# One encoder layer: pooled, attention and recurrent branches, then gated feed-forward

A Trainium2 kernel in Tile, and a series of changes to it. Each change is traced through the code, then its result is given.

The kernel normalises 512 tokens of width 1024, transposes them on TensorE into `hT`, and streams weight chunks through a list of jobs that project into the recurrent, attention and pooling branches, merge them through sigmoid gates, and then run a gated feed-forward part and a final norm. Weights and activations are split into a high and a low `F32R` half, and a weight product, as in `cols_mm` and `product`, is summed from three matmul terms in PSUM. Part of the gate and feed-forward products use block sums and differences of weights and activations (`PairChunk.add`, `Forms.make`) to save multiplications. PSUM is handed out by `bank` as two `tp`, three `mm` and three `rc` slots. Data dependences and slot releases are tracked from the traced accesses, while `tc.issue_after` and `behind` add same-engine ordering edges, and `pipe.run` interleaves the generator streams.

## The inputs

The reference program's inputs, by name, type and shape:

~~~text
x: float32 [1, 512, 1024]
norm1_g: float32 [1, 1024]
w_in: float32 [1, 1024, 7680]
pool_w: float32 [1, 4, 128, 128]
pool_scale: float32 [1, 512]
lam_q1: float32 [1, 64]
lam_k1: float32 [1, 64]
lam_q2: float32 [1, 64]
lam_k2: float32 [1, 64]
diff_norm_g: float32 [1, 128]
hgrn_lb: float32 [2, 1, 512]
hgrn_norm_g: float32 [1, 128]
w_up_pool: float32 [1, 512, 1024]
w_up_attn: float32 [1, 512, 1024]
w_up_rec: float32 [1, 512, 1024]
w_out: float32 [1, 1024, 1024]
norm2_g: float32 [1, 1024]
w_ffn_in: float32 [1, 1024, 5632]
w_ffn_out: float32 [1, 2816, 1024]
final_norm_g: float32 [1024]
~~~

## The kernel

This version passes the check below. Parts that the changes do not touch are left out, as marked.

~~~python
from contextlib import ExitStack, contextmanager
from itertools import islice
import numpy as np
import concourse.bass as bass
import concourse.tile as tile
from concourse import mybir
from concourse.masks import make_identity
from concourse._compat import with_exitstack
F32 = mybir.dt.float32
F32R = mybir.dt.float32r
U8 = mybir.dt.uint8
AF = mybir.ActivationFunctionType
ALU = mybir.AluOpType
PSUM = bass.MemoryType.PSUM
P = 128
S = 512
D = 1024
NB = S // P
KT = D // P
HEADS = 4
FFN = 2816
FT = FFN // P
EPS = 1e-6
WINDOWS = (2, 4, 8, 16)
LEVELS = (1, 2, 4, 8, 16, 32, 64)
OFF = {n: 512 * i for i, n in enumerate(("u", "aq", "ak", "av", "rq", "rf", "rb", "ri", "rg"))}
GATE0 = 9 * 512
def strided(t, offset, dims):
    return bass.AP(tensor=t.tensor, offset=t.offset + offset, ap=[list(t.ap[0])] + [list(d) for d in dims])
# ... lines 30 to 33 left out
    def mark(self, name):
        self.events[name] = self.t
    def run(self, streams):
        live = [[g, 0.0, None, None] for g in streams]
        small = False
        while live:
            for s in live:
                if s[2] is not None and s[2][1] in self.events:
                    s[1] = max(s[1], self.events[s[2][1]] + s[2][2])
                    s[2] = None
            free = [s for s in live if s[2] is None]
            assert free, [s[2] for s in live]
            small |= sum(s[3] is not None and s[1] <= self.t for s in free) > 1
            now = [s for s in free if s[1] + (0.0 if small else s[3] or 0.0) <= self.t]
            s = min(now, key=lambda s: (s[0] is streams[-1], bool(s[3]))) if now else None
            if s is None:
                s = min(free, key=lambda s: s[1] + (s[3] or 0.0))
                self.t = max(self.t, s[1])
            small = s[3] is not None
            try:
                y = next(s[0])
            except StopIteration:
                live = [o for o in live if o is not s]
                continue
            s[1] = self.t
            s[3] = None
            if y is not None and y[0] == "w":
                s[1] = self.t + y[1]
                s[3] = y[2] if len(y) > 2 else None
            elif y is not None:
                s[2] = y
@with_exitstack
def encoder_kernel(ctx: ExitStack, tc: tile.TileContext, x, norm1_g, w_in, pool_w, pool_scale,
# ... lines 67 to 72 left out
    def pool(name, bufs=1, **kw):
        return tc.tile_pool(name=name, bufs=bufs, **kw)
# ... lines 75 to 81 left out
    def transpose(out_, in_, idn):
        tc.keep_in_program_order(nc.tensor.transpose(out_, in_, idn))
        pipe.t += 0.108
    def pad(where, nbytes, name):
        where.tile([P, nbytes // 4], F32, name=name, bufs=1)
# ... lines 87 to 92 left out
    def bank(name, shape=(P, 512)):
        return psum.tile(list(shape), F32, name=name, bufs=2 if name == "tp" else 3)
    x2d = x[0]
    xblk = x2d.rearrange("(b p) d -> b p d", p=P)
    warm = const.tile([P, 1], F32, name="warm")
    nc.vector.memset(warm, 0.0)
    warmed = nc.scalar.activation(out=warm, in_=warm, func=AF.Exp).ins
    ident = const.tile([P, P], F32, name="ident")
    make_identity(nc, ident)
    fixed = const.tile([P, 2], F32, name="fixed")
# ... lines 103 to 105 left out
    mhalf = const.tile([P, 8], F32, name="mhalf")
    nc.vector.memset(mhalf, -0.5)
    masks = const.tile([P, len(LEVELS), P], U8, name="masks")
    vcol = const.tile([P, 14], F32, name="vcol")
    gain_a = const.tile([P, 1], F32, name="gain_a")
    lb = const.tile([P, 8], F32, name="lb")
    om = const.tile([P, 8], F32, name="om")
    nlam = const.tile([P, 1], F32, name="nlam")
    pscale = vcol[:, 0:4]
    gain_r = vcol[:, 13:14]
    def pow_mhalf(dst, src):
        return nc.gpsimd.tensor_tensor(out=dst, in0=src, in1=mhalf[:, :src.shape[1]], op=ALU.pow).ins
    def rsqrt_eps(dst, mean):
        ms = small.tile([P, 8], F32, name="ms")[:, :mean.shape[1]]
# ... lines 120 to 122 left out
    LAST, FF = {}, {}
    class Chunk:
        def __init__(self, src, a, b, where=None):
            self.src, self.a, self.b, self.raw, self.left, self.where = src, a, b, None, 0, where
        def ready(self):
            return self.where is None or self.where in LAST
        def load(self):
            self.raw = (LAST[self.where] if self.where else wraw).tile([P, self.a, self.b], F32, name="raw")
            return nc.sync.dma_start(out=self.raw, in_=self.src).ins
    class Part:
        def __init__(self, chunk, view, a, b, wpool=None, skip=0):
            self.chunk, self.view, self.a, self.b, self.wpool, self.skip = chunk, view, a, b, wpool, skip
            chunk.left += 1
        def ready(self):
            return True
        def split(self):
            self.hi, self.lo = split_w(self.view(self.chunk.raw), self.a, self.b, self.wpool, self.skip)
            self.chunk.left -= 1
    def split_w(view, a, b, wpool=None, skip=0):
        n, k = a * b, skip // 4
        hi, lo = ((wpool or wsp).tile([P, n if wpool else 1088], F32R, name=name)[:, k:k + n]
                  .rearrange("p (a b) -> p a b", a=a) for name in ("whi", "wlo"))
        nc.scalar.copy(out=hi, in_=view)
        LAST["wlo"] = nc.vector.tensor_tensor(out=lo, in0=view, in1=hi.bitcast(F32), op=ALU.subtract).ins
        return hi, lo
    class Jobs:
# ... lines 149 to 153 left out
        limit = 3
        def add(self, parts, body):
            self.jobs.append((parts, body))
            for p in parts:
                if p not in self.parts:
                    self.parts.append(p)
                if p.chunk not in self.chunks:
                    self.chunks.append(p.chunk)
# ... lines 162 to 177 left out
        def stream(self, n):
            for parts, body in islice(self.jobs, self.i, self.i + n):
                self.i += 1
                self.pump(parts)
                yield from body(*parts)
                later = [p for ps, _ in self.jobs[self.i:self.i + 1] for p in ps]
                self.held -= sum(1 for p in parts if p not in later and not p.wpool)
                self.pump()
    jobs = Jobs()
    class PairChunk:
# ... lines 188 to 190 left out
        def ready(self):
            return self.where is None or self.where in LAST
        def load(self):
            self.raw = (LAST[self.where] if self.where else wraw).tile([P, 2, KT, P], F32, name="raw")
            self.sums = None
            for c, src in enumerate(self.srcs):
                last = nc.sync.dma_start(out=self.raw[:, c], in_=src).ins
            return last
        def add(self, where=None, after=((), ())):
            half = KT // 2 * P
            sums = self.sums = (LAST["ws"].tile([P, 4, half], F32, name="sums", bufs=1)
                                if where is None else FF["hid0"][:, where:where + 4, :])
            w11, w12 = strided(self.raw, 0, [[1, half]]), strided(self.raw, half, [[1, half]])
            with behind(after[0]):
                nc.vector.tensor_tensor(out=strided(sums, 0, [[2 * half, 2], [1, half]]),
                                        in0=strided(self.raw, 0, [[3 * half, 2], [1, half]]),
                                        in1=strided(self.raw, 2 * half, [[0, 2], [1, half]]), op=ALU.add)
            with behind(after[1]):
                nc.vector.tensor_tensor(out=sums[:, 3], in0=sums[:, 2], in1=w11, op=ALU.add)
                nc.vector.tensor_tensor(out=sums[:, 1], in0=sums[:, 3], in1=w12, op=ALU.add)
    @contextmanager
    def behind(after):
        with ExitStack() as st:
            for i in after:
                st.enter_context(tc.issue_after(i))
            yield
    class PairPart:
        wpool = None
        def __init__(self, chunk, which, skip):
            self.chunk, self.which, self.skip = chunk, which, skip
            chunk.left += 1
# ... lines 222 to 228 left out
        def sums_and_split(self):
            k = KT // 2
            if self.which in (1, 2):
# ... lines 232 to 234 left out
                hi = LAST["ws"].tile([P, 2, k * P], F32R, name="shi")
                nc.scalar.copy(out=hi, in_=view)
                lo = LAST["ws"].tile([P, 2, k * P], F32R, name="slo")
# ... lines 238 to 246 left out
            self.chunk.left -= 1
    def pair_parts(name, src1, src2, after=(None,) * 4, skip=0):
        ch = PairChunk(src1, src2)
        ch.name = name
        ch.after = after
        return [PairPart(ch, i, skip) for i in range(4)]
    def product(ps, part, n, r, start):
        terms = [(part.hi, r[0]), (part.hi, r[1]), (part.lo, r[0])]
        for i, (w, m) in enumerate(terms):
            for k in range(KT // 2):
                mm(ps, w[:, n, k, :], m[:, k, :], start and i == 0 and k == 0,
                   i == 2 and k == KT // 2 - 1, True)
                if k % 2:
                    yield
    class Forms:
        def __init__(self, hT):
            h, t = KT // 2, S // 2
            blocks = {n: tuple(x[:, a * h:a * h + h, b * t:b * t + t] for x in hT)
                      for n, a, b in (("r11", 0, 0), ("r12", 0, 1), ("r21", 1, 0), ("r22", 1, 1))}
            self.__dict__.update(blocks)
        def make(self, pool_, full, v):
            h, t = KT // 2, S // 2
            pad(pool_, 192, "forms_a")
            hi = pool_.tile([P, 4, h, t], F32R, name="fhi")
            lo = pool_.tile([P, 4, h, t], F32R, name="flo")
            f = {n: full[:, a * h:a * h + h, b * t:b * t + t]
                 for n, a, b in (("r11", 0, 0), ("r12", 0, 1), ("r21", 1, 0), ("r22", 1, 1))}
            v = [v[:, 6 - 2 * i:8 - 2 * i].rearrange("p a (b t) -> p (a b) t", t=t) for i in range(4)]
            order = ("d", "n2", "n1", "n4")
            last = [None]
            def dve(form, **kw):
                with tc.issue_after(last[0]) if last[0] else ExitStack():
                    last[0] = form(**kw).ins
            def done(i):
                on_act = nc.scalar.copy(out=hi[:, i], in_=v[i]).ins
                setattr(self, order[i], (hi[:, i], lo[:, i]))
                dve(tt, out=lo[:, i], in0=v[i], in1=hi[:, i].bitcast(F32), op=ALU.subtract)
                return on_act, last[0]
            tt, stt = nc.vector.tensor_tensor, nc.vector.scalar_tensor_tensor
            for c in (slice(0, P), slice(P, t)):
                r11, r12, r22, v0, v1, v2 = (x[:, :, c] for x in (f["r11"], f["r12"], f["r22"], *v[:3]))
                dve(tt, out=v0, in0=r22, in1=r12, op=ALU.subtract)
                last[0] = LAST["hT_lo"] if c.start == 0 else last[0]
                dve(stt, out=v1, in0=v0, scalar=-1.0, in1=r11, op0=ALU.mult, op1=ALU.subtract)
                dve(tt, out=v2, in0=r11, in1=r12, op=ALU.subtract)
            done(1)
            FF["forms_mid"] = done(2)
            dve(stt, out=v[3], in0=v[1], scalar=-1.0, in1=f["r21"], op0=ALU.mult, op1=ALU.subtract)
            done(0)
            FF["forms_end"] = done(3)
    class SplitForms(Forms):
        def stream(self, pool_, work):
            h, t = KT // 2, S // 2
            hi = pool_.tile([P, 4, h, t], F32R, name="ghi")
            lo = pool_.tile([P, 4, h, t], F32R, name="glo")
            tt, stt = nc.vector.tensor_tensor, nc.vector.scalar_tensor_tensor
            step = ("w", 1.25)
            def total(n):
                v = work.tile([P, h, t], F32, name="gsum")
# ... lines 306 to 334 left out
            parts(3, "n4", n4)
    def col_parts(w, nk, c0, ncols, step=None):
        v = w.rearrange("(kt p) c -> p kt c", p=P)
        step = step or 2048 // nk
        per = 1024 // nk
        for c in range(c0, c0 + ncols, step):
            n = min(step, c0 + ncols - c)
            ch = Chunk(v[:, :, c:c + n], nk, n)
            for j in range(0, n, per):
                yield Part(ch, lambda raw, j=j: raw[:, :, j:j + per], nk, per)
    def row_parts(w, kt0, nk, c0, wpool=None):
        v = w.rearrange("(kt p) c -> p kt c", p=P)
        for k in range(kt0, kt0 + nk, 4):
            n = min(4, kt0 + nk - k)
            ch = Chunk(v[:, k:k + n, c0:c0 + 512], n, 512)
            for j in range(0, n, 2):
                yield Part(ch, lambda raw, j=j: raw[:, j:j + 2, :], 2, 512, wpool)
    def quarter_parts(w, c0, n, where=None, skip=0):
        v = w.rearrange("(kt p) c -> p kt c", p=P)
        for c in range(0, n, 256):
            ch = Chunk(v[:, :, c0 + c:c0 + c + 256], KT, 256, where if c else None)
            yield slice(c, c + 256), [Part(ch, lambda raw, j=j: raw[:, j:j + 4, :], 4, 256, None, skip)
                                       for j in (0, 4)]
    def cols_mm(ps, part, r, nk, sub=0, lo_col=0, n=512, r_lo_last=False):
        c = slice(lo_col, lo_col + n)
        ws = slice(sub * P, sub * P + P)
        terms = [(part.hi, r[0]), (part.hi, r[1]), (part.lo, r[0])]
        if r_lo_last:
            terms[1:] = terms[:0:-1]
        for i, (w, m) in enumerate(terms):
            for k in range(nk):
                mm(ps[:, c], w[:, k, ws], m[:, k, c], i == 0 and k == 0, i == 2 and k == nk - 1)
                if k % 2:
                    yield
# ... lines 369 to 376 left out
    def norm_rows(src, g_b, work, after=None):
        sq = work.tile([P, D], F32, name="hrow")
        ss = small.tile([P, 1], F32, name="ss")
        with tc.issue_after(after) if after is not None else ExitStack():
            on_act = nc.scalar.activation(out=sq, in_=src, func=AF.Square, scale=D ** -0.5, accum_out=ss).ins
        rstd = small.tile([P, 1], F32, name="rstd")
        rsqrt_eps(rstd, ss)
        h = work.tile([P, D], F32, name="hrow")
        for half in range(2):
            cs = slice(half * 512, half * 512 + 512)
            on_dve = nc.vector.scalar_tensor_tensor(out=h[:, cs], in0=src[:, cs], scalar=rstd, in1=g_b[:, cs],
                                                    op0=ALU.mult, op1=ALU.mult).ins
        return h, on_dve, on_act
    def rows_T(h, hT, b, half, after=None, where="tp", full=None):
        hi, lo = hT
        pt = bank(where, (P, 4, P))
        for j in range(4):
            c = half * 4 + j
            transpose(pt[:, j, :], h[:, c * P:(c + 1) * P], ident)
        ks = slice(half * 4, half * 4 + 4)
        bs = slice(b * P, (b + 1) * P)
        on_act = nc.scalar.copy(out=hi[:, ks, bs], in_=pt).ins
        if full is not None:
            nc.scalar.copy(out=full[:, ks, bs], in_=pt)
        with tc.issue_after(after) if after is not None else ExitStack():
            LAST["hT_lo"] = nc.vector.tensor_tensor(out=lo[:, ks, bs], in0=pt, in1=hi[:, ks, bs].bitcast(F32),
                                                    op=ALU.subtract).ins
        LAST["hT_hi"] = on_act
        return on_act
# ... lines 406 to 408 left out
    GATE = {}
    stY = ExitStack()
    def y_arena(stack, name):
        return stack.enter_context(pool(name, side="right")).tile([P, 4160], F32R, name="y_arena")
# ... lines 413 to 415 left out
    hT = (hTp.tile([P, KT, S], F32R, name="hT_hi"), hTp.tile([P, KT, S], F32R, name="hT_lo"))
# ... lines 417 to 423 left out
    g_b = xg.tile([P, D], F32, name="g1b")
    vecs = xg.tile([14, P], F32, name="vecs")
    g_rows = xg.tile([KT, P], F32, name="g1r")
# ... lines 427 to 430 left out
    for b in range(NB):
        t = xp.tile([P, D], F32, name="xin")
# ... lines 433 to 437 left out
        if b >= 1:
            c = OFF[("rq", "rf", "rb")[b - 1]]
            t = xraw.tile([P, KT, P], F32, name="raw0")
# ... lines 441 to 447 left out
    lam4 = xg.tile([P, 4, 64], F32, name="lam4")
    for i, l in enumerate((lam_q1, lam_k1, lam_q2, lam_k2)):
        nc.sync.dma_start(out=lam4[:, i, :], in_=l.broadcast_to([P, 64]))
    maskf = xg.tile([P, len(LEVELS), P], F32, name="maskf")
    nc.sync.dma_start(out=maskf, in_=c_masks)
    def busy(n):
        ps = bank("mm")
        for _ in range(n):
            mm(ps[:, 0:P], ident, ident, True, True)
    busy(6)
    gt = bank("tp")
    transpose(gt[:, 0:KT], g_rows, ident[0:KT, 0:KT])
    busy(1)
    g_cols = xg.tile([P, KT], F32, name="g1c")
    nc.vector.tensor_copy(out=g_cols, in_=gt[:, 0:KT])
    for half in range(2):
        gt = bank("rc", (P, 4, P))
        for j in range(4):
            transpose(gt[:, j, :], g_cols[:, half * 4 + j:half * 4 + j + 1].to_broadcast([P, P]), ident)
        (nc.scalar.copy if half else nc.vector.tensor_copy)(
            out=g_b[:, half * 512:half * 512 + 512], in_=gt.rearrange("p a b -> p (a b)"))
    probe = xg.tile([P, 1024], F32R, name="probe")
    nc.scalar.copy(out=probe, in_=ident.rearrange("p (o c) -> p o c", o=1).to_broadcast([P, 8, P]))
    ps = bank("mm")
    for _ in range(11):
        mm(ps[:, 0:256], probe[:, 32:32 + P], probe[:, 0:256], True, True)
    class First:
        wpool = None
    first = []
    def first_split(after, lo_after=None):
        f = First()
        with behind((after,) if lo_after is None else (after, lo_after)):
            f.hi, f.lo = split_w(first_raw[len(first)], KT, P, None, 64)
        first.append(f)
    h01 = [norm_rows(xt[b], g_b, xw) for b in range(2)]
    on_act = []
    for b in range(2):
        where = ("tp", "rc")[b]
        after = h01[1][1] if b == 0 else LAST["wlo"]
        rows_T(h01[b][0], hT, b, 0, after, where)
        on_act.append(rows_T(h01[b][0], hT, b, 1, after, where))
        if b == 0:
            first_split(h01[1][2], LAST["hT_lo"])
    h23 = [norm_rows(xt[b], g_b, xw, on_act[1])[0] for b in range(2, 4)]
    first_split(on_act[1])
    first_split(on_act[1])
    jobs.held = 3
    def small_vectors():
        vt = bank("tp")
        transpose(vt[:, 0:14], vecs, ident[0:14, 0:14])
        nc.vector.tensor_copy(out=vcol, in_=vt[:, 0:14])
        nc.vector.tensor_scalar(out=gain_a, in0=vcol[:, 12:13], scalar1=1.0 - (0.8 - 0.6), scalar2=None, op0=ALU.mult)
        raw_lb = vcol[:, 4:12]
        sm = xg.tile([P, 8], F32, name="sm")
        rs = xg.tile([P, 8], F32, name="rs")
        nc.vector.tensor_tensor(out=sm, in0=raw_lb, in1=raw_lb, op=ALU.subtract)
        nc.scalar.activation(out=sm, in_=sm, func=AF.Exp)
        nc.vector.reciprocal(out=rs, in_=sm)
        nc.vector.tensor_tensor(out=sm, in0=sm, in1=rs, op=ALU.mult)
        nc.vector.tensor_tensor(out=lb, in0=sm, in1=sm, op=ALU.subtract)
        nc.vector.tensor_scalar(out=om, in0=lb, scalar1=-1.0, scalar2=1.0, op0=ALU.mult, op1=ALU.add)
        lsum = xg.tile([P, 2], F32, name="lsum")
        ltmp = xg.tile([P, 64], F32, name="ltmp")
        for i in range(2):
            nc.vector.tensor_tensor_reduce(out=ltmp, in0=lam4[:, 2 * i, :], in1=lam4[:, 2 * i + 1, :], scale=1.0,
                                           scalar=0.0, op0=ALU.mult, op1=ALU.add, accum_out=lsum[:, i:i + 1])
        nc.scalar.activation(out=lsum, in_=lsum, func=AF.Exp)
        nc.vector.tensor_tensor(out=nlam, in0=lsum[:, 1:2], in1=lsum[:, 0:1], op=ALU.subtract)
        nc.vector.tensor_scalar(out=nlam, in0=nlam, scalar1=0.8 - 0.6, scalar2=None, op0=ALU.subtract)
    ps0 = [bank("mm") for _ in range(3)]
    for i in range(3):
        for n, _ in enumerate(cols_mm(ps0[i], first[i], hT, KT, 0, 0, 256, i == 0)):
            if (i, n) in ((1, 5), (2, 5)):
                b = 1 + i
                rows_T(h23[b - 2], hT, b, 0)
                rows_T(h23[b - 2], hT, b, 1)
    with tc.issue_after(LAST["hT_lo"]):
        small_vectors()
        nc.vector.tensor_copy(out=masks, in_=maskf)
    st0.close()
    def head_norm(o_ps, tmp, gain, r0=None, bufs=2, slack=0.0):
        og = tmp.tile([P, S], F32, name="og", bufs=bufs)
        sq = tmp.tile([P, S], F32, name="sqo", bufs=bufs)
        nc.scalar.activation(out=sq, in_=o_ps, func=AF.Square)
        nc.scalar.activation(out=og, in_=o_ps, func=AF.Copy, scale=gain)
        yield ("w", 1.3, slack)
        sp = bank("tp")
        for b in range(NB):
            mm(sp[:, b:b + 1], sq[:, b * P:(b + 1) * P], onesD, True, True)
        r = small.tile([P, NB], F32, name="rso")
        if r0 is None:
            rsqrt_eps(r, sp[:, 0:NB])
        else:
            m = small.tile([P, NB], F32, name="mo")
# ... lines 542 to 551 left out
    def new_y(yp):
        return yp.tile([P, 4, S], F32R, name="y_hi"), yp.tile([P, 4, S], F32R, name="y_lo")
    class Merged:
        def __init__(self):
            self.halves = []
        def grow(self, pool_):
            self.halves.append(pool_.tile([P, 4, S], F32, name="merged"))
# ... lines 559 to 563 left out
    PAD = 8
    def gate_tile():
        return gp.tile([P, S + 2 * PAD], F32, name="gate")
    def gate_job(idx, dt, extra=None, after=None):
        def body(part):
            if after:
                yield ("e", after, 0.0)
            ps = bank("mm")
            yield from cols_mm(ps, part, hT, KT)
            sg = GATE[extra].tile([P, S], F32, name="gate2") if extra else gate_tile()[:, 0:S]
            nc.scalar.activation(out=sg, in_=ps, func=AF.Sigmoid)
            gate_sb[idx, dt] = sg
        return body
    def gate_pair_bodies(idx, dt):
        c = {}
        def sigmoid(out_, in_, scale=1.0):
            nc.scalar.activation(out=out_, in_=in_, func=AF.Sigmoid, scale=scale)
        def first(part):
            f = LAST["gforms"]
            c["x"], c["zy"] = bank("mm")[:, 0:256], bank("rc")
# ... lines 584 to 595 left out
        def third(part):
            f = LAST["gforms"]
            yield from product(c["x"], part, 0, f.d, False)
            nc.vector.tensor_tensor(out=c["b"][:, 256:], in0=c["x"], in1=c["b"][:, 256:], op=ALU.add)
            yield from product(c["y"], part, 1, f.r22, False)
            nc.vector.tensor_tensor(out=c["a"], in0=c["a"], in1=c["zy"], op=ALU.add)
# ... lines 602 to 606 left out
        return first, second, third, fourth
    def up_job(idx, dt, y, first, last_hl):
        def body(part):
            ps = bank("mm")
            yield from cols_mm(ps, part, y(), 4, dt % 2)
            if part.skip and dt % 2:
                mm(bank("tp"), part.lo[:, 3, P:2 * P], y()[0][:, 3, :], True, True)
            sg = gate_sb.pop((idx, dt))
            if first:
                nc.vector.tensor_tensor(out=merged[:, dt, :], in0=ps, in1=sg, op=ALU.mult)
                return
            nc.vector.tensor_tensor(out=sg, in0=ps, in1=sg, op=ALU.mult)
            total = sg if last_hl else merged[:, dt, :]
            nc.vector.tensor_tensor(out=total, in0=merged[:, dt, :], in1=sg, op=ALU.add)
            if last_hl:
                hi, lo = last_hl()
                nc.scalar.copy(out=hi[:, dt, :], in_=total)
                nc.vector.tensor_tensor(out=lo[:, dt, :], in0=total, in1=hi[:, dt, :].bitcast(F32),
                                        op=ALU.subtract)
        return body
    class Branch:
        def __init__(self, idx, y, w_up, first=False, last_hl=None):
            self.idx, self.y, self.first, self.last_hl = idx, y, first, last_hl
            self.gates = col_parts(w_in2, KT, GATE0 + idx * D, D)
            self.ups = col_parts(w_up[0], 4, 0, D)
        def add_gates(self, dts, extra=None, after=None):
            for dt in dts:
                jobs.add([next(self.gates)], gate_job(self.idx, dt, extra, after))
# ... lines 635 to 654 left out
    v_rec = rv.tile([P, NB, 512], F32, name="v_rec")
    def front_tiles(h):
        fronts[h] = (rh.tile([P, 4, S], F32, name="kq", bufs=3),
                     rh.tile([P, 2, S], F32, name="f", bufs=3), rh.tile([P, S], F32, name="q", bufs=3))
# ... lines 659 to 677 left out
    def front_job(h, i):
        def body(part):
            if i == 0:
                if h >= 3:
                    yield ("e", f"O{h - 3}", 0.0)
                front_tiles(h)
            ps = bank("mm")
            yield from cols_mm(ps, part, hT, KT)
            front_evac(h, i, ps)
            if i == 2:
                mark(f"F{h}")
        return body
    def values_job(cs, evac, last):
        def body(*parts):
            for b in range(NB):
                ps = bank("mm")[:, 0:256]
                yield from rows_mm(ps, hT, slice(b * P, (b + 1) * P), parts, 4)
                evac(b, cs, ps)
            if last:
                mark(last)
        return body
    def v_rec_evac(b, cs, ps):
        nc.scalar.copy(out=v_rec[:, b, cs], in_=ps)
    def rec_gate_job(h):
        def body(part):
            ps = bank("mm")
            yield from cols_mm(ps, part, hT, KT)
            sg = rh.tile([P, S], F32, name="sg", bufs=3)
            nc.scalar.activation(out=sg, in_=ps, func=AF.Sigmoid)
            nc.vector.tensor_tensor(out=sg, in0=ps, in1=sg, op=ALU.mult)
            sgs[h] = sg
            mark(f"G{h}")
        return body
    def rec_scan(h):
# ... lines 712 to 715 left out
        kd = rh.tile([P, S], F32, name="kc", bufs=3)
        pyr = rh.tile([P, 2, S], F32, name="pyr", bufs=3)
        pt = rh.tile([P, NB, P], F32, name="pt", bufs=3)
        kT = rh.tile([P, 6, P], F32, name="kT", bufs=3)
# ... lines 720 to 722 left out
        def key_copy(n):
            kc = rh.tile([P, S], F32, name="kc", bufs=3)
# ... lines 725 to 776 left out
        st = rh.tile([P, 6, P], F32, name="st", bufs=2)
# ... lines 778 to 813 left out
    def add_rec_gate(h):
        jobs.add([next(cols["rg"])], rec_gate_job(h))
# ... lines 816 to 819 left out
    add_rec_gate(0)
    for i, (cs, parts) in enumerate(vparts):
        jobs.add(parts, values_job(cs, v_rec_evac, "V" if i else None))
    add_rec_gate(1)
    add_front(3)
    add_rec_gate(2)
    add_rec_gate(3)
    br_rec.add_gates(range(4))
    att = {}
    ATT = {}
    cols.update({n: col_parts(w_in2, KT, OFF[n], 512, P) for n in ("aq", "ak")})
    def first_query_job(part):
        ATT["aq0"] = bank("mm")
        yield from cols_mm(ATT["aq0"], part, hT, KT)
    jobs.add([next(cols["aq"])], first_query_job)
    n_rec = len(jobs.jobs)
    def att_front_job(h, what):
        top, bot = slice(0, 64), slice(64, 128)
        def body(part=None):
            if what == "aq":
                if h >= 2:
                    yield ("e", f"QK{h - 2}", 0.0)
                att[h] = {n: ATT["ah"].tile([P, S], F32R, name=n) for n in ("q0", "q1", "k0", "k1", "l0", "l1")}
            t = att[h]
            if part is None:
                ps = ATT["aq0"]
            else:
                ps = bank("mm")
                yield from cols_mm(ps, part, hT, KT)
            if what == "aq":
                for n, own, other in (("q0", top, bot), ("q1", bot, top)):
                    nc.scalar.activation(out=t[n][own, :], in_=ps[own, :], func=AF.Copy, scale=-0.125)
                    nc.vector.scalar_tensor_tensor(out=t[n][other, :], in0=ps[own, :], scalar=-0.125,
                                                   in1=t[n][own, :].bitcast(F32), op0=ALU.mult, op1=ALU.subtract)
                return
            for n, l, own, other in (("k0", "l0", top, bot), ("k1", "l1", bot, top)):
                nc.scalar.copy(out=t[n][own, :], in_=ps[own, :])
                nc.scalar.copy(out=t[n][other, :], in_=ps[own, :])
                nc.vector.tensor_tensor(out=t[l][own, :], in0=ps[own, :], in1=t[n][own, :].bitcast(F32),
                                        op=ALU.subtract)
                nc.scalar.copy(out=t[l][other, :], in_=t[l][own, :].bitcast(F32))
            mark(f"AF{h}")
        return body
    def v_att_evac(b, cs, ps):
        vh, vl = ATT["v"]
        nc.scalar.copy(out=vh[:, b, cs], in_=ps)
        nc.vector.tensor_tensor(out=vl[:, b, cs], in0=ps, in1=vh[:, b, cs].bitcast(F32), op=ALU.subtract)
    def att_head(h):
# ... lines 868 to 872 left out
        strip = ATT["strip"].tile([P, 896], F32, name="strip")
        nc.sync.dma_start(out=strip, in_=c_dist[h])
        zz = at.tile([P, NB, 2], F32, name="zz")
        rr = at.tile([P, NB], F32, name="rr")
        probs = {}
        def scores(i):
            bs = slice(i * P, (i + 1) * P)
            mx = small.tile([P, 2], F32, name="mx")
            ex = []
            for c in range(2):
# ... lines 883 to 885 left out
                s = at.tile([P, S], F32, name=f"s{c}")
# ... lines 887 to 891 left out
            co = small.tile([P, 2], F32, name="co")
# ... lines 893 to 932 left out
        nc.scalar.copy(out=y_attn[0][:, h, :], in_=og)
        nc.vector.tensor_tensor(out=y_attn[1][:, h, :], in0=og, in1=y_attn[0][:, h, :].bitcast(F32),
                                op=ALU.subtract)
    def add_att(h):
        for n in ("aq", "ak"):
            jobs.add([next(cols[n])] if (h, n) != (0, "aq") else [], att_front_job(h, n))
    add_att(0)
    add_att(1)
    aparts = list(quarter_parts(w_in2, OFF["av"], 512, None, 192))
    for i, (cs, parts) in enumerate(aparts):
        jobs.add(parts, values_job(cs, v_att_evac, "VA" if i else None))
    add_att(2)
    br_rec.add_ups(range(0, 2))
    add_att(3)
    POOL = {}
    def pool_job(g):
        def body(part):
            ps = bank("mm")
            yield from cols_mm(ps, part, hT, KT)
            u = POOL[g] = gate_tile()
            nc.vector.memset(u[:, 0:PAD], 0.0)
            nc.vector.memset(u[:, PAD + S:], 0.0)
            nc.scalar.copy(out=u[:, PAD:PAD + S], in_=ps)
            mark(f"U{g}")
# ... lines 957 to 965 left out
    def pool_windows():
        stt = nc.vector.scalar_tensor_tensor
        for g, win in enumerate(WINDOWS):
# ... lines 969 to 972 left out
            while m < win:
                a, c = (-1, 0) if m == 1 else (-(m // 2), m // 2)
                nlo, nhi = lo_t - a, hi_t - c
                nxt = POOL["t"].tile([P, S + 2 * PAD], F32, name="win")
# ... lines 977 to 988 left out
    def pool_mix():
# ... lines 990 to 992 left out
        for g in range(4):
            yield ("w", 4.0)
            d = POOL[g][:, PAD:PAD + S]
            hi, lo = (POOL["t"].tile([P, S], F32R, name=n) for n in ("dhi", "dlo"))
# ... lines 997 to 1024 left out
    OUT = {}
    def out_quarter_job(cs, first):
        def body(*parts):
            m, x2 = LAST["m"], LAST["x2"]
            pss = {}
            for b in range(3 if first else 0):
                pss[b] = bank("mm")[:, 0:256]
                yield from rows_mm(pss[b], m, slice(b * P, (b + 1) * P), parts, 4, range(KT - 2))
            for b in range(NB):
                ps = pss.get(b)
                if ps is None:
                    ps = bank("mm")[:, 0:256]
                yield from rows_mm(ps, m, slice(b * P, (b + 1) * P), parts, 4, range(KT - 2 if b in pss else 0, KT))
                nc.vector.tensor_tensor(out=x2[:, b, cs], in0=x2[:, b, cs], in1=ps, op=ALU.add)
        return body
    def out_last_job():
        def body(*parts):
            done = []
            for b in range(NB):
                ps = bank("mm")
                yield from rows_mm(ps, LAST["m"], slice(b * P, (b + 1) * P), parts, 2)
                x2 = LAST["x2"]
                nc.vector.tensor_tensor(out=x2[:, b, 512:], in0=x2[:, b, 512:], in1=ps, op=ALU.add)
                if b == 0:
                    wlo = (LAST["wlo"],)
                    pairs[1][1].chunk.add(4, (wlo, wlo))
                OUT[b], rows, _ = norm_rows(x2[:, b, :], OUT["g"], OUT["w"])
                mark(f"N{b}")
                if b < 2:
                    done.append((rows,))
                if b == 1:
                    pairs[2][1].chunk.add(0, done)
        return body
    def norm2_stream():
        for b in range(NB):
            yield ("e", f"N{b}", 4.2)
            h = OUT.pop(b)
            rows_T(h, OUT["hT"], b, 0, full=OUT["full"])
            rows_T(h, OUT["hT"], b, 1, full=OUT["full"])
            mark(f"H{b}")
    for cs, parts in quarter_parts(w_out[0], 0, 512, "wx"):
        jobs.add(parts, out_quarter_job(cs, cs.start == 0))
    class Late:
        def tile(self, *a, **k):
            return LAST["wp"].tile(*a, **k)
# ... lines 1070 to 1072 left out
    def ffn_pair_evac(j, pg, pu):
        sl = FF["t"].tile([P, S], F32, name="silu")
# ... lines 1075 to 1089 left out
    class TilePart:
        wpool = None
        def __init__(self, chunk, c):
            self.chunk, self.c = chunk, c
            chunk.left += 1
# ... lines 1095 to 1101 left out
    def unread(part):
        w = part.hi.rearrange("p n k c -> p (n k c)")
        for skip in (0, 16):
            mm(bank("tp"), w[:, 0:P], w[:, skip:skip + 512], True, True)
    def ffn_pair_bodies(j):
        c = {}
        def first(part):
            f = FF["forms"]
            c["x"], c["zy"] = bank("mm")[:, 0:256], bank("rc")
            c["u"] = FF["u"].tile([P, S], F32, name="u")
            yield from product(c["x"], part, 0, f.r11, True)
            nc.scalar.copy(out=c["u"][:, 0:256], in_=c["x"])
            yield from product(c["zy"][:, 0:256], part, 1, f.r21, True)
            if j == 4:
                unread(part)
        def second(part):
            f = FF["forms"]
            y = c["y"] = c["zy"][:, 256:]
            if j == 2:
                with behind(FF["s12_2"]):
                    ffn_pair_evac(0, *FF["first"])
            c["g"] = FF["t"].tile([P, S // 2], F32, name="g2")
            for n, _ in enumerate(product(c["x"], part, 1, f.n2, False)):
# ... lines 1125 to 1128 left out
            yield from product(y, part, 0, f.n1, True)
            FF["y1"] = (nc.scalar.copy(out=c["g"], in_=y).ins,)
        def third(part):
            f = FF["forms"]
            c["sl"] = FF["t"].tile([P, S], F32, name="silu")
            yield from product(c["x"], part, 0, f.d, False)
            on_dve = nc.vector.tensor_tensor(out=c["g"], in0=c["x"], in1=c["g"], op=ALU.add).ins
            if j == 1:
                FF["g1"] = (on_dve,)
            nc.scalar.activation(out=c["sl"][:, 256:], in_=c["g"], func=AF.Silu, scale=-1.0)
            yield from product(c["y"], part, 1, f.r22, False)
            nc.vector.tensor_tensor(out=c["u"], in0=c["u"], in1=c["zy"], op=ALU.add)
# ... lines 1141 to 1161 left out
    PLAIN = ((0, 1), (2, 3), (4, 5), (6, 7), (20, 21))
    LOW, HIGH, NS = 12, 16, 4
    LAST_JOB = len(PLAIN) - 1
    wo = w_ffn_out[0].rearrange("(kt p) c -> p kt c", p=P)
    ORDER = ((2, 0), (3, 0), (2, 1), (3, 1), (0, 1), (1, 1), (0, 0), (1, 0))
    def hid_split(i):
        if i in hid_parts or i > LAST_JOB:
            return
        hi, lo = (LAST["ws"].tile([P, 2, S], F32R, name=n) for n in ("shi", "slo"))
# ... lines 1171 to 1180 left out
    def out_sums(b, c0, w, col, out_=None):
        x = out_cols(b, c0, w)
        junk = FF["t"].tile([P, S], F32, name="silu")
# ... lines 1184 to 1191 left out
    def out_rstd(b, n):
        st = [FF["stats"][:, 4 * b + i:4 * b + i + 1] for i in range(n)]
        ms = small.tile([P, 1], F32, name="ss2")
# ... lines 1195 to 1199 left out
        rstd = small.tile([P, 1], F32, name="rstd")
        pow_mhalf(rstd, ms)
        return rstd, on_dve
    def out_store(b, rstd, src=None):
        a, c = out_cols(b, 512, 512), out_cols(b, 0, 512)
        nc.scalar.activation(out=a, in_=a, func=AF.Copy, scale=rstd)
# ... lines 1206 to 1208 left out
    SV = {"A": {}, "B": {}}
    NT = {"A": NS, "B": 2}
    def sv_load(name, k, h):
        c = NS if name == "r12" else 0
        SV["A"][name] = FF["hid"][0][:, c:c + NS, :] if name in ("r12", "r22") else (
            FF["lw"].tile([P, NS, 512], F32, name=name))
# ... lines 1215 to 1222 left out
    B_LOW, B_HIGH = 8, 10
# ... lines 1224 to 1227 left out
    def sv_left(g, n):
        v, nt = SV[g][n], NT[g]
        if g == "B":
            hi, lo = (wsp.tile([P, 1088], F32R, name=m)[:, 0:512].rearrange("p (a b) -> p a b", a=nt)
# ... lines 1232 to 1236 left out
    def sv_right(g, n):
        v = SV[g][n]
        if g == "B":
            hi, lo = (LAST["ws"].tile([P, 2, S], F32R, name=m) for m in ("shi", "slo"))
# ... lines 1241 to 1255 left out
    def sv_s1_s3(g):
        v = SV[g]
        v["s1"] = (FF["lw"].tile([P, NS, 256], F32, name="s1") if g == "A" else
                   FF["u"].tile([P, S], F32, name="u").rearrange("p (a b) -> p a b", a=2))
# ... lines 1260 to 1270 left out
    def sv_d_n1(g):
        v = SV[g]
        v["d"] = LAST["ws"].tile([P, NS, 512], F32, name="sums", bufs=1) if g == "A" else FF["hid"][2][:, 6:8, :]
# ... lines 1274 to 1284 left out
    LEFT, RIGHT = {}, {}
# ... lines 1286 to 1310 left out
    def plain_job(i):
        def body(*parts):
            if i == 0:
                names = ("mm", "rc", "mm", "rc", "tp", "tp", "mm", "rc")
                FF["acc"] = {o: bank(n) for o, n in zip(ORDER, names)}
            hid_split(i)
            hid_split(i + 1)
            t = hid_parts[i]
            for n, (b, h) in enumerate(ORDER):
                acc, bs = FF["acc"][b, h], slice(b * P, (b + 1) * P)
                for kk in range(2):
                    for m, (a, j) in enumerate([(0, "hi"), (1, "hi"), (0, "lo")]):
                        mm(acc, t[a][:, kk, bs], getattr(parts[h], j)[:, kk, :], (i, kk, m) == (0, 0, 0),
                           (i, kk, m) == (LAST_JOB, 1, 2) and (b, h) not in ((0, 0), (1, 0)), True)
                if i == LAST_JOB and n < 6:
                    out_add(b, 512 * h, acc)
                if n == 3:
                    sv_prepare(i)
                yield
        return body
    def sv_product(ps, n, i, start, stop, cols=slice(0, 512)):
        bs = slice(i * P, (i + 1) * P)
        terms = [(g, a, j) for g in ("A", "B") for a, j in ((0, 0), (1, 0), (0, 1))]
# ... lines 1334 to 1337 left out
    def seven_job():
# ... lines 1339 to 1408 left out
        src = FF["u"].tile([P, S], F32, name="u")
# ... lines 1410 to 1429 left out
    with ExitStack() as st:
# ... lines 1431 to 1435 left out
        POOL["rc"] = st.enter_context(pool("prc")).tile([P, 4, 2, 8], F32, name="rcnt")
# ... lines 1437 to 1440 left out
        ATT["v"] = (ap1.tile([P, NB, 512], F32R, name="va_hi"), ap1.tile([P, NB, 512], F32R, name="va_lo"))
        ATT["aT"] = (ap1.tile([P, NB, S], F32R, name="aT_hi"), ap1.tile([P, NB, S], F32R, name="aT_lo"))
# ... lines 1443 to 1450 left out
    with ExitStack() as st:
# ... lines 1452 to 1454 left out
        POOL["w"] = pp.tile([P, 4, P], F32, name="pw")
        POOL["whi"], POOL["wlo"] = (pp.tile([P, 4, P], F32R, name=n) for n in ("pwhi", "pwlo"))
# ... lines 1457 to 1470 left out
    LAST["x2"] = ctx.enter_context(pool("x2p")).tile([P, NB, D], F32, name="x2")
    nc.sync.dma_start(out=LAST["x2"], in_=x2d.rearrange("(b p) d -> p b d", p=P))
    h2p = ctx.enter_context(pool("h2p"))
    pad(h2p, 192, "h2_a")
    OUT["hT"] = (h2p.tile([P, KT, S], F32R, name="h2_hi"), h2p.tile([P, KT, S], F32R, name="h2_lo"))
    pad(h2p, 64, "h2_b")
    fp = ctx.enter_context(pool("fp"))
    FF["stats"] = fp.tile([P, 64], F32, name="stats")
    hp = ctx.enter_context(pool("hp"))
    full = OUT["full"] = hp.tile([P, KT, S], F32, name="hid")
    FF["u"] = ctx.enter_context(pool("fu", 2))
    FF["hid0"] = ctx.enter_context(pool("hpa")).tile([P, 8, S], F32, name="hid0")
    with ExitStack() as st:
        OUT["w"] = st.enter_context(pool("nw", 2))
        OUT["g"] = st.enter_context(pool("ng")).tile([P, D], F32, name="g2b")
        nc.sync.dma_start(out=OUT["g"], in_=norm2_g.broadcast_to([P, D]))
        FF["forms"] = Forms(OUT["hT"])
        pipe.run([norm2_stream(), jobs.stream(n_out - n_last)])
    stM.close()
    stY.close()
    FF["t"] = ctx.enter_context(pool("ft", 2))
    hpb = ctx.enter_context(pool("hpb"))
    LAST["ws"] = ctx.enter_context(pool("wss", 2))
    with ExitStack() as st:
        sums = hpb.tile([P, KT, S], F32, name="hid2")
        FF["forms"].make(st.enter_context(pool("forms")), full, sums)
        FF["hid"] = [FF["hid0"]] + [p.tile([P, 8, S], F32, name=n) for p, n in ((hp, "hid"), (hpb, "hid2"))]
        jobs.limit = 4
        pipe.run([jobs.stream(n_ffn - n_out)])
    FF["g"] = ctx.enter_context(pool("gf")).tile([P, D], F32, name="gfb")
    nc.sync.dma_start(out=FF["g"], in_=final_norm_g.rearrange("(o d) -> o d", o=1).broadcast_to([P, D]))
    FF["lw"] = ctx.enter_context(pool("lw"))
    pad(FF["lw"], 192, "lw_a")
    pipe.run([jobs.stream(len(jobs.jobs) - n_ffn)])
_INS = ["x", "norm1_g", "w_in", "pool_w", "pool_scale", "lam_q1", "lam_k1", "lam_q2", "lam_k2",
        "diff_norm_g", "hgrn_lb", "hgrn_norm_g", "w_up_pool", "w_up_attn", "w_up_rec", "w_out",
        "norm2_g", "w_ffn_in", "w_ffn_out", "final_norm_g"]
_OUTS = [((1, S, D), "float32")]
# ... lines 1509 to 1523 left out
def kernel(**inputs):
# ... lines 1525 to 1533 left out
    for name, a in given.items():
        arrays[f"in_{name}_dram"] = a
        args.append(nc.dram_tensor(f"in_{name}_dram", a.shape, _mybir.dt.from_np(a.dtype), kind="ExternalInput").ap())
    for i, (shape, dtype) in enumerate(_OUTS):
        dt = _mybir.dt.from_np(_np.dtype(dtype))
        args.append(nc.dram_tensor(f"out_{i}_dram", shape, dt, kind="ExternalOutput").ap())
# ... lines 1540 to 1545 left out
~~~

## The check

Each version is built for the chip and then run in the instruction-level simulator with its race detector on. The run must end, and the outputs must be finite and agree with the reference within bounds. A version can fail by a data race (a PSUM bank conflict among them), a semaphore race, a deadlock, NaN or inf, wrong values, a read of memory that it has not written, or a refusal by the build. The simulator fills memory that was never written with NaN and refuses most reads of bytes that still belong to an earlier tile. Tile gives a tile its slot at its first write; tiles of one tag take their slots in the order in which the code first writes them, while other ready work may be reordered; a deadlock over slots is found when the kernel is built.

## Change 1, to the kernel above

~~~diff
--- before.py
+++ after.py
@@ -286,7 +286,6 @@
             for c in (slice(0, P), slice(P, t)):
                 r11, r12, r22, v0, v1, v2 = (x[:, :, c] for x in (f["r11"], f["r12"], f["r22"], *v[:3]))
                 dve(tt, out=v0, in0=r22, in1=r12, op=ALU.subtract)
-                last[0] = LAST["hT_lo"] if c.start == 0 else last[0]
                 dve(stt, out=v1, in0=v0, scalar=-1.0, in1=r11, op0=ALU.mult, op1=ALU.subtract)
                 dve(tt, out=v2, in0=r11, in1=r12, op=ALU.subtract)
             done(1)
@@ -477,7 +476,7 @@
     def first_split(after, lo_after=None):
         f = First()
         with behind((after,) if lo_after is None else (after, lo_after)):
-            f.hi, f.lo = split_w(first_raw[len(first)], KT, P, None, 64)
+            f.hi, f.lo = split_w(first_raw[len(first)], KT, P)
         first.append(f)
     h01 = [norm_rows(xt[b], g_b, xw) for b in range(2)]
     on_act = []
~~~

The change drops the line in `Forms.make` that re-points `last[0]` at `LAST["hT_lo"]`, and makes `first_split` call `split_w` without the skip of 64 bytes. Two things are to be checked: whether the `v0`, `v1` and `v2` operations stay correctly ordered without the edge to `LAST["hT_lo"]`, and whether each read of the `whi` and `wlo` tiles made by `first_split` covers only written bytes.

`dve` wraps each form after the first in `tc.issue_after(last[0])` and stores the new instruction. The dropped line stood after the `v0` call, so it steered only `v1` of the first half. `LAST["hT_lo"]` is the VectorE subtract into `lo[:, ks, bs]` of `OUT["hT"]`, a tile that `v0`, `v1` and `v2` neither read nor write. Their inputs are slices of `full`, written by `nc.scalar.copy(out=full[:, ks, bs], in_=pt)` in the earlier run, and `v1` reads `v0`. Both are traced read-after-write dependences and stay. `v1` now follows `v0` and `v2` follows `v1`, so every edge points back to an earlier instruction and no cycle exists.

In `split_w`, `skip=0` makes `k` 0, and `n` is 8 × 128 = 1024 in a tile 1088 wide. The views become columns 0 to 1023 in place of 16 to 1039. `nc.scalar.copy(out=hi, in_=view)` writes all 1024 of `whi`, and the subtract writes all 1024 of `wlo`. `cols_mm` reads `w[:, k, ws]` with `k` from 0 to 7 and `ws` 0:128, so its highest column is 1023. The unwritten 64 columns lie outside both views.

Verdict: it passes the check.

Result: the version passed the check.

## Change 2, to the kernel above

~~~diff
--- before.py
+++ after.py
@@ -142,7 +142,7 @@
         n, k = a * b, skip // 4
         hi, lo = ((wpool or wsp).tile([P, n if wpool else 1088], F32R, name=name)[:, k:k + n]
                   .rearrange("p (a b) -> p a b", a=a) for name in ("whi", "wlo"))
-        nc.scalar.copy(out=hi, in_=view)
+        LAST["whi"] = nc.scalar.copy(out=hi, in_=view).ins
         LAST["wlo"] = nc.vector.tensor_tensor(out=lo, in0=view, in1=hi.bitcast(F32), op=ALU.subtract).ins
         return hi, lo
     class Jobs:
@@ -384,7 +384,8 @@
         h = work.tile([P, D], F32, name="hrow")
         for half in range(2):
             cs = slice(half * 512, half * 512 + 512)
-            on_dve = nc.vector.scalar_tensor_tensor(out=h[:, cs], in0=src[:, cs], scalar=rstd, in1=g_b[:, cs],
+            g = g_b[half] if isinstance(g_b, list) else g_b[:, cs]
+            on_dve = nc.vector.scalar_tensor_tensor(out=h[:, cs], in0=src[:, cs], scalar=rstd, in1=g,
                                                     op0=ALU.mult, op1=ALU.mult).ins
         return h, on_dve, on_act
     def rows_T(h, hT, b, half, after=None, where="tp", full=None):
@@ -457,15 +458,20 @@
     busy(6)
     gt = bank("tp")
     transpose(gt[:, 0:KT], g_rows, ident[0:KT, 0:KT])
-    busy(1)
+    ps = bank("mm")
+    for _ in range(2):
+        transpose(ps[:, 0:P], ident, ident)
     g_cols = xg.tile([P, KT], F32, name="g1c")
     nc.vector.tensor_copy(out=g_cols, in_=gt[:, 0:KT])
+    g_ps = []
     for half in range(2):
         gt = bank("rc", (P, 4, P))
         for j in range(4):
             transpose(gt[:, j, :], g_cols[:, half * 4 + j:half * 4 + j + 1].to_broadcast([P, P]), ident)
-        (nc.scalar.copy if half else nc.vector.tensor_copy)(
-            out=g_b[:, half * 512:half * 512 + 512], in_=gt.rearrange("p a b -> p (a b)"))
+        g_ps.append(gt.rearrange("p a b -> p (a b)"))
+    def gain_copy(half, after):
+        with tc.issue_after(after):
+            return nc.scalar.copy(out=g_b[:, half * 512:half * 512 + 512], in_=g_ps[half]).ins
     probe = xg.tile([P, 1024], F32R, name="probe")
     nc.scalar.copy(out=probe, in_=ident.rearrange("p (o c) -> p o c", o=1).to_broadcast([P, 8, P]))
     ps = bank("mm")
@@ -479,18 +485,21 @@
         with behind((after,) if lo_after is None else (after, lo_after)):
             f.hi, f.lo = split_w(first_raw[len(first)], KT, P, None, 64)
         first.append(f)
-    h01 = [norm_rows(xt[b], g_b, xw) for b in range(2)]
+    h01 = [norm_rows(xt[b], g_ps, xw) for b in range(2)]
+    gain_copy(0, h01[1][2])
     on_act = []
     for b in range(2):
-        where = ("tp", "rc")[b]
+        where = (("tp", "tp"), ("rc", "mm"))[b]
         after = h01[1][1] if b == 0 else LAST["wlo"]
-        rows_T(h01[b][0], hT, b, 0, after, where)
-        on_act.append(rows_T(h01[b][0], hT, b, 1, after, where))
+        rows_T(h01[b][0], hT, b, 0, after, where[0])
+        on_act.append(rows_T(h01[b][0], hT, b, 1, after, where[1]))
         if b == 0:
             first_split(h01[1][2], LAST["hT_lo"])
-    h23 = [norm_rows(xt[b], g_b, xw, on_act[1])[0] for b in range(2, 4)]
     first_split(on_act[1])
-    first_split(on_act[1])
+    gain_copy(1, LAST["whi"])
+    h23 = [norm_rows(xt[b], g_b, xw, LAST["whi"]) for b in (2, 3)]
+    first_split(h23[1][2], h23[1][1])
+    h23 = [h[0] for h in h23]
     jobs.held = 3
     def small_vectors():
         vt = bank("tp")
@@ -517,10 +526,10 @@
     ps0 = [bank("mm") for _ in range(3)]
     for i in range(3):
         for n, _ in enumerate(cols_mm(ps0[i], first[i], hT, KT, 0, 0, 256, i == 0)):
-            if (i, n) in ((1, 5), (2, 5)):
+            if (i, n) in ((1, 11), (2, 3)):
                 b = 1 + i
-                rows_T(h23[b - 2], hT, b, 0)
-                rows_T(h23[b - 2], hT, b, 1)
+                rows_T(h23[b - 2], hT, b, 0, None, ("tp", "rc")[b - 2])
+                rows_T(h23[b - 2], hT, b, 1, None, ("tp", "rc")[b - 2])
     with tc.issue_after(LAST["hT_lo"]):
         small_vectors()
         nc.vector.tensor_copy(out=masks, in_=maskf)
~~~

The change feeds the first two norms their gain from PSUM through `g_ps`, copies it to `g_b` later, and reorders the opening splits, norms and transposes. Two things are to be checked: whether the `rc` and `mm` slots are freed in an order that lets every later `bank` call be served, and whether the edges among `gain_copy`, `h23` and the third `first_split` form no cycle with the `hrow` slots.

`g_ps` takes two of the three `rc` slots, block 1's first `rows_T` the third, and block 3's two calls need a fourth and a fifth. The `g_ps` banks are read by the first two norms and by `gain_copy`, all traced earlier and none waiting on block 3. Of the `mm` banks, the first three have no reader. The fourth, block 1's second half, is read by a copy, and by a subtract behind the first split's `LAST["wlo"]`; neither waits on a `ps0` bank. So the three `ps0` banks get slots. Each VectorE multiply of the first two norms takes one PSUM tensor input, the limit that the Trainium skill's PSUM page sets for VectorE.

`gain_copy(1, LAST["whi"])` follows the second split and is traced before `h23`, so both halves of `g_b` are written for its reads. The third split stands behind block 3's norm. Block 3's `hrow` tiles can wait only on squares, which nobody reads, or on transposes of blocks 0 to 2. Block 2's come at `(1, 11)`, the last of `cols_mm`'s 12 yields, before any matmul on `first[2]`. No circle closes.

Verdict: it passes the check.

Result: the version passed the check.

## Change 3, on top of change 1

~~~diff
--- before.py
+++ after.py
@@ -824,27 +824,19 @@
     add_rec_gate(2)
     add_rec_gate(3)
     br_rec.add_gates(range(4))
+    n_rec = len(jobs.jobs)
     att = {}
     ATT = {}
-    cols.update({n: col_parts(w_in2, KT, OFF[n], 512, P) for n in ("aq", "ak")})
-    def first_query_job(part):
-        ATT["aq0"] = bank("mm")
-        yield from cols_mm(ATT["aq0"], part, hT, KT)
-    jobs.add([next(cols["aq"])], first_query_job)
-    n_rec = len(jobs.jobs)
     def att_front_job(h, what):
         top, bot = slice(0, 64), slice(64, 128)
-        def body(part=None):
+        def body(part):
             if what == "aq":
                 if h >= 2:
                     yield ("e", f"QK{h - 2}", 0.0)
                 att[h] = {n: ATT["ah"].tile([P, S], F32R, name=n) for n in ("q0", "q1", "k0", "k1", "l0", "l1")}
             t = att[h]
-            if part is None:
-                ps = ATT["aq0"]
-            else:
-                ps = bank("mm")
-                yield from cols_mm(ps, part, hT, KT)
+            ps = bank("mm")
+            yield from cols_mm(ps, part, hT, KT)
             if what == "aq":
                 for n, own, other in (("q0", top, bot), ("q1", bot, top)):
                     nc.scalar.activation(out=t[n][own, :], in_=ps[own, :], func=AF.Copy, scale=-0.125)
@@ -932,9 +924,10 @@
         nc.scalar.copy(out=y_attn[0][:, h, :], in_=og)
         nc.vector.tensor_tensor(out=y_attn[1][:, h, :], in0=og, in1=y_attn[0][:, h, :].bitcast(F32),
                                 op=ALU.subtract)
+    cols.update({n: col_parts(w_in2, KT, OFF[n], 512, P) for n in ("aq", "ak")})
     def add_att(h):
         for n in ("aq", "ak"):
-            jobs.add([next(cols[n])] if (h, n) != (0, "aq") else [], att_front_job(h, n))
+            jobs.add([next(cols[n])], att_front_job(h, n))
     add_att(0)
     add_att(1)
     aparts = list(quarter_parts(w_in2, OFF["av"], 512, None, 192))
~~~

The change removes `first_query_job`, sets `n_rec` before the attention jobs, and has `att_front_job` compute head 0's query in a bank of its own. Two things are to be checked: whether `n_rec` divides the job list so that each `jobs.stream` run has the parts and pools its bodies use, and whether head 0's `aq` product fills its `mm` bank before `q0` and `q1` are evacuated.

`stream(n)` takes the next `n` jobs from `self.i`. Ahead of `n_rec`, only `first_query_job` has left the list; the job after the boundary is still `att_front_job(0, "aq")`, which read `ATT["ah"]` on that side already. What moves across is one projection, needing `hT`, an `mm` bank and a part, the same things the following `"ak"` job uses. `cols.update` stands before the first `add_att`, and `next(cols["aq"])` yields head 0's columns first. `jobs.add` therefore records parts and chunks in the same order: `aq` and `ak` of head 0, then of head 1. The boundary holds.

With its part, the body takes `ps = bank("mm")` and exhausts `cols_mm(ps, part, hT, KT)`: three terms of eight matmuls on columns 0 to 511, start on the first and stop on the 24th. Only then are the evacuations traced, so each read of `ps[own, :]` depends on all 24. ScalarE and VectorE write opposite 64-row halves of `q0` and `q1`, filling both. No printed line still reads `ATT["aq0"]`.

Verdict: it passes the check.

Result: the version passed the check.
